# A change to a kernel

A Trainium2 kernel in raw Bass. Each change is traced through the code before it is run; then its result is given, and at the end why.

## The inputs

From the reference program:

~~~python
D_MODEL = 1024
BATCH = 1
SEQ = 256
DEPTH = 2
N_HEADS = 16
QK_NOPE_DIM = 64
QK_ROPE_DIM = 32
QK_DIM = QK_NOPE_DIM + QK_ROPE_DIM
V_HEAD_DIM = 64
Q_LORA_RANK = 384
KV_LORA_RANK = 256
ROPE_THETA = 10000.0
Q_BLOCK = 128
HYENA_WIDTH = 1024
HYENA_ORDER = 2
SHORT_CONV_WIDTH = 3
FILTER_EMB_DIM = 33
FILTER_HIDDEN = 64
DECAY_TARGET = 1e-2
FAST_DECAY_PCT = 0.3
SLOW_DECAY_PCT = 1.5
N_EXPERTS = 16
EC_CAPACITY_FACTOR = 2
EXPERT_FF = 1408
N_BRANCHES = 2
RMS_EPS = 1e-6
COL_Q = 0
COL_KV = COL_Q + Q_LORA_RANK
COL_KROPE = COL_KV + KV_LORA_RANK
COL_HYENA = COL_KROPE + QK_ROPE_DIM
COL_GATE = COL_HYENA + (HYENA_ORDER + 1) * HYENA_WIDTH
IN_COLS = COL_GATE + N_BRANCHES * D_MODEL
kernel_name = "hybrid_mla_hyena_ec_moe_encoder"
~~~

The reference program's inputs, by name, type and shape:

~~~text
x: float32 [1, 256, 1024]
norm1_w: float32 [2, 1024]
w_in: float32 [2, 1024, 5792]
q_a_norm_w: float32 [2, 384]
w_q_b: float32 [2, 384, 1536]
kv_a_norm_w: float32 [2, 256]
w_kv_b: float32 [2, 256, 2048]
q_norm_w: float32 [2, 96]
k_norm_w: float32 [2, 96]
short_conv_w: float32 [2, 3, 3072]
short_conv_b: float32 [2, 3072]
filt_w1: float32 [2, 33, 64]
filt_b1: float32 [2, 64]
filt_freq1: float32 [2, 64]
filt_w2: float32 [2, 64, 64]
filt_b2: float32 [2, 64]
filt_freq2: float32 [2, 64]
filt_w3: float32 [2, 64, 2048]
filt_skip: float32 [2, 2, 1024]
w_attn_branch: float32 [2, 1024, 1024]
w_hyena_branch: float32 [2, 1024, 1024]
w_out: float32 [2, 1024, 1024]
norm2_w: float32 [2, 1024]
router_w: float32 [2, 1024, 16]
expert_w_gate: float32 [2, 16, 1024, 1408]
expert_w_up: float32 [2, 16, 1024, 1408]
expert_w_down: float32 [2, 16, 1408, 1024]
~~~

## The kernel

This version passes the check below. Parts that the changes do not touch are left out, as marked.

~~~python
from contextlib import ExitStack
import concourse.bass as bass
from concourse import mybir
F32 = mybir.dt.float32
ALU = mybir.AluOpType
ACT = mybir.ActivationFunctionType
AX = mybir.AxisListType
ds = bass.ds
P = 128
D, S, DEPTH = 1024, 256, 2
SB, DB = S // P, D // P
NH, NOPE, ROPE, VD = 16, 64, 32, 64
QK = NOPE + ROPE
# ... lines 14 to 18 left out
CAP = 2 * S // E
GROUP = P // CAP
NG = E // GROUP
CT = P // CAP
FB = 3
FT = FB * P
# ... lines 25 to 29 left out
HW = 512
QC = 256
# ... lines 32 to 49 left out
SCR = NF_TILES * D + A_COLS - REGION
# ... lines 51 to 63 left out
C_ID = 0
# ... lines 65 to 82 left out
V_CW = V_KVA + KVB
# ... lines 84 to 87 left out
W_N2, W_RT = 0, DB
EP = 32
W_N = DB + DB * EP
def build(nc, x, vecs, fvecs, qkw_in, consts_in, decay_in, w_lat, w_q_b, units_in,
          filt12, filt3, filt3_next, w_ga, w_gbu, w_down, w_down_last, out):
    with ExitStack() as ctx:
# ... lines 94 to 102 left out
        xt = sb("x", SB * D)
        xnT_t = sb("xnT", DB * S)
# ... lines 105 to 108 left out
        fvec = sb("fvec", W_N)
        qkw = sb("qkw", 2 * QK)
        small = sb("small", 344)
        ps_t = ctx.enter_context(nc.psum_tensor("ps", [P, 8, 512], F32))
        def bank(b, n=512, off=0, rows=P, row0=0):
            return ps_t[row0:row0 + rows, b, off:off + n]
        ident = cst[:, C_ID:C_ID + P]
        x3 = xt[:, :].rearrange("p (b d) -> p b d", b=SB)
        xnT = xnT_t[:, :].rearrange("p (i s) -> p i s", i=DB)
        xn2 = xnT_t[:, :].rearrange("p (b d) -> p b d", b=SB)
        uT = uT_t[:, :].rearrange("p (c s) -> p c s", s=S)
        aT = aT_t[:, :].rearrange("p (i s) -> p i s", s=S)
# ... lines 121 to 123 left out
        k0 = SB * NH * QK
        k4 = R[:, k0:2 * k0].rearrange("p (b h c) -> p b h c", b=SB, h=NH)
        v_t = R[:, 2 * k0:2 * k0 + SB * D].rearrange("p (b c) -> p b c", b=SB)
# ... lines 127 to 129 left out
        h1T = (R[0:64, 10688:10688 + S], xnT_t[0:64, 960:960 + S])
        rr = (R[0:64, 10944:10944 + 768], xnT_t[0:64, 192:960])
        habs = (R[:, 10688:11712], xnT_t[:, 1024:2048])
# ... lines 133 to 142 left out
        hflt = ([W[:, i * 1024:(i + 1) * 1024].rearrange("p (b c) -> p b c", b=SB) for i in range(2)],
                [spec[1][:, 1, 0:SB, HW:D], xnT_t[:, 0:1024].rearrange("p (b c) -> p b c", b=SB)])
# ... lines 145 to 151 left out
        mT = uT_t[:, 2048:4096].rearrange("p (i s) -> p i s", s=S)
# ... lines 153 to 158 left out
        pick = uT_t[:, SCR + 2560 + FT:SCR + 2816 + FT].rearrange("p (b c) -> p b c", b=SB)
# ... lines 160 to 167 left out
        n1 = small[:, 0:4]
        lr = small[:, 4:12]
        r2 = small[:, 340:344]
        ssqk = small[:, 12:76]
        rqk = small[:, 76:140]
        kr = small[:, 140:204].rearrange("p (b t c) -> p b t c", b=SB, t=2)
        krA = small[:, 204:268].rearrange("p (b t c) -> p b t c", b=SB, t=2)
        kss = small[:, 268:270]
        nmax = small[:, 270:274]
        rsum = small[:, 274:278]
# ... lines 178 to 183 stand in the diff
        qsq_rows = uT_t[:, 3072:6144].rearrange("p (r c) -> p r c", c=QK)
        ksq_rows = aT_t[:, :].rearrange("p (r c) -> p r c", c=NOPE)
        pos_flat = late[:, FT + 48:FT + 48 + SB * E]
        sg = [ring[:, M1AT + i * 512:M1AT + (i + 1) * 512] for i in range(3)]
# ... lines 188 to 197 left out
        def unit8(L, n):
            return unit(L, n).rearrange("p (i c) -> p i c", i=DB)
        def second_home(L, e):
            return e % 2 == 1 or (L < DEPTH - 1 and e == E - 2)
        wg_a = (ring[:, GBU:2 * SLOT], region[:, NF_TILES * D:NF_TILES * D + A_COLS])
# ... lines 203 to 205 left out
        wd = R[:, 0:NF_TILES * D].rearrange("p (r d) -> p r d", r=NF_TILES)
        wd_last = R[:, 0:NF_TILES * D].rearrange("p (c r d) -> p c r d", c=D // QC, r=NF_TILES)
        names = """one_dve half_dve consts_in dft_in vec_in fvec_in qkw_in filt_in decay_in wqb_in filt3_in wgbu_in wga_third_in wga_last_in wu_tail_in out_done
        norm1_rms r_dve r2_dve xT_psum xw_dve xw_act r_psum xnT_dve lat_psum lat_rms lat_ready latT_psum latT_dve latT_act
        filt_psum arg_dve sin_act q_psum q_act kv_psum kv_dve ksq_act qkss_dve qkrms_act qw_pool kw_pool rqk_dve qkr_pool qkw_scaled qk_ready
        proj_psum conv_act conv_dve
        qkT_psum qkT_act score_psum max_dve exp_act p_dve pT_psum pT_dve pv_psum oT_act
# ... lines 213 to 219 stand in the diff
        s = {n: sem(n) for n in names}
        x_in = [sem(f"x_in{t}") for t in range(SB)]
        wlat_in = [sem(f"wlat_in{k}") for k in range(2)]
        wd_in = [sem(f"wd_in{b}") for b in range(5)]
# ... lines 224 to 227 left out
        def _(sp):
            for L in range(DEPTH):
                def unit_is_used(n):
                    if n == 0:
                        sp.wait_ge(s["kv_psum"], (L + 1) * 8)
                    elif n < 7:
                        sp.wait_ge(s["proj_psum"], L * 24 + 4 * n)
                    elif n < 11:
                        sp.wait_ge(s["gate_psum"], L * 8 + (4 if n < 9 else 8))
# ... lines 237 to 243 stand in the diff
                else:
                    sp.wait_ge(s["h_dve"], (L + 1) * 4)
                sp.wait_ge(s["up_done"], L * E + FREE)
                for k in range(2):
# ... lines 248 to 260 left out
                sp.wait_ge(s["xs_dve"], L * NG * 4 + FREE)
                sp.dma_start(fvec[:, :], fvecs[L]).then_inc(s["fvec_in"], 16)
# ... lines 263 to 273 left out
                def load_gate_a_second(c0, c1):
                    cols = slice(c0 - NF_TILES * D, c1 - NF_TILES * D)
# ... lines 276 to 283 left out
                def load_down(e):
                    sp.dma_start(R[:, 0:NF_TILES * D], w_down[L * E + e]).then_inc(wd_in[0], 16)
                def load_down_block(e, b, arrived):
                    cols = slice(CT * D * b, CT * D * b + len(TILES[b]) * D)
# ... lines 288 to 322 left out
                load_gate_a_second(NF_TILES * D, 12 * 1024)
                load_gate_a_second(REGION + 2048, REGION + SCR)
                sp.wait_ge(s["lgT_psum"], (L + 1) * SB)
                load_gate_a_second(12 * 1024 + SPARE, REGION - 3072)
                sp.wait_ge(s["xn2_act"], (L + 1) * SB)
# ... lines 328 to 358 left out
            for k, cols in enumerate((slice(0, 2 * QC), slice(2 * QC, 3 * QC), slice(3 * QC, D))):
                sp.wait_ge(s["x_dve"], DEPTH * E * 4 + X_FREE - 2 + k)
                sp.dma_start(out[0, :, cols].rearrange("(b p) d -> p b d", p=P), x3[:, :, cols]).then_inc(s["out_done"], 16)
            sp.wait_ge(s["out_done"], 48)
        @block.gpsimd
        def _(pool):
            def sum_of_halves(L):
                for it in range(4):
                    pool.wait_ge(s["habs_act"], L * 4 + it + 1)
                    nc.gpsimd.tensor_tensor(habs[L][:, 0:HW], habs[L][:, 0:HW], habs[L][:, HW:2 * HW],
                                            ALU.add).then_inc(s["habs_pool"], 1)
            for L in range(DEPTH):
# ... lines 371 to 382 left out
                pool.drain()
# ... lines 384 to 396 left out
        def _(pe):
            mm = nc.tensor.matmul
            tp = nc.tensor.transpose
# ... lines 400 to 406 left out
            def filter_hidden(L, k):
# ... lines 408 to 412 left out
                else:
                    pe.wait_ge(s["consts_in"], 16)
                    pe.wait_ge(s["sin_act"], 2 * L + 1)
                    mm(bank(7, S), w12[L][:, 64:64 + P], h1T[L], start=True, stop=True).then_inc(s["filt_psum"], 1)
# ... lines 417 to 473 left out
            for L in range(DEPTH):
# ... lines 475 to 622 left out
                def z_transposed(it):
# ... lines 624 to 631 left out
                    for par in range(2):
                        for j in range(4):
                            m = tp(bank(par, P, j * P), uT[:, 4 * c + j, par::2], ident)
                    m.then_inc(s["zT_psum"], 1)
                def to_spectrum(it):
# ... lines 637 to 643 left out
                    for f in range(2):
                        for par in range(2):
                            m = mm(bank(2 * f + par, rows=NK), basis(par, f), z_t[:, c, par], start=True, stop=True)
                        m.then_inc(s["zf_psum"], 1)
                def from_spectrum(it):
# ... lines 649 to 651 left out
                    for j in range(4):
                        for par in range(2):
                            for f in range(2):
                                a = C_IF + (2 * par + f) * P
                                m = mm(bank(5 + j // 2, P, (j % 2) * S + par * P), yf[:, 2 * par + f, j * P:(j + 1) * P],
# ... lines 657 to 659 left out
                def branch(i, g):
# ... lines 661 to 670 left out
                    for k in range(DB):
                        m = mm(bank(2 * (i % 2) + 1, S, g * S), unit8(L, n)[:, k, j * P:(j + 1) * P],
                               (uT if g else aT)[:, k], start=k == 0, stop=k == DB - 1)
# ... lines 674 to 727 left out
                def w_out(t, c, k0, k1):
                    if t == 0 and k0 == 0:
                        unit_arrived(L, 15 + c)
                    for k in range(k0, k1):
                        if t == 0 and c == 0 and k == DB - 1:
                            pe.wait_ge(s["merged_dve"], (L + 1) * 8)
                        m = mm(bank(4 + 2 * t + c), mT[:, k, t * P:(t + 1) * P], unit8(L, 15 + c)[:, k],
# ... lines 735 to 755 stand in the diff
                       start=True, stop=True).then_inc(s["lg_psum"], 1)
                pe.wait_ge(s["merged_dve"], L * 8 + 7)
                pe.wait_ge(s["consts_in"], 16)
                w_out(0, 0, 0, DB)
                w_out(0, 1, 0, DB)
# ... lines 761 to 778 stand in the diff
                    t, c = k // 2, k % 2
                    return mm(bank(4 + k), ident, x3[:, t, c * HW:(c + 1) * HW], start=True, stop=False)
                held(0)
                busy(3)
                pe.wait_ge(s["aff_dve"], (L + 1) * SB)
                for t in range(SB):
                    m = tp(bank(0, P, t * P, rows=E), aff[:, t], ident)
# ... lines 786 to 792 left out
                for t in range(SB):
                    m = tp(bank(1, E, t * E), work[:, t * P:(t + 1) * P], ident[0:E, 0:E])
                m.then_inc(s["leftT_psum"], 1)
                busy(1)
                pe.wait_ge(s["dft_in"], 16)
                pe.wait_ge(s["picked_dve"], L + 1)
                tri = cst[:, C_TRI:C_TRI + P]
                mm(bank(0, SB * E, S), tri, picked, start=True, stop=False)
                mm(bank(0, E, S + E), ones.to_broadcast([P, P]), picked[:, 0:E], start=False,
# ... lines 802 to 808 stand in the diff
                    def picked_rows(b):
                        if b >= 2:
# ... lines 811 to 816 stand in the diff
                    picked_rows(0)
                    picked_rows(1)
                    if g:
                        picked_rows(2)
                        picked_rows(3)
                    for q in range(GROUP):
                        e = g * GROUP + q
                        n = L * E + e
                        def product(b, w, i):
                            for j in range(CT):
# ... lines 827 to 829 left out
                                m = mm(bank(b, QW[j], rows=CAP, row0=CAP * j), xs[:, i, q * CAP:(q + 1) * CAP],
# ... lines 831 to 842 left out
                        if L == DEPTH - 1 and last and q == GROUP - 1:
                            pe.wait_ge(s["wga_last_in"], 16)
                        pe.wait_ge(s["sil_act"], n + FREE)
                        for i in range(DB):
# ... lines 847 to 849 left out
                            if q == 0 and i % 2 == 0:
                                pe.wait_ge(s["xs_dve"], 4 * (L * NG + g) + i // 2 + 1 + FREE)
# ... lines 852 to 860 left out
                        for i in range(1, DB):
                            if last and q == GROUP - 1 and i == UP_TAIL:
# ... lines 863 to 872 left out
                        for t in range(SB):
                            m = tp(bank(0 if e < HELD else 4, P, t * P), gsel[:, t], ident)
                        m.then_inc(s["gselT_psum"], 1)
                        pe.wait_ge(s["hid_dve"], n + 1 + FREE)
                        for b in range(FB):
                            r = CAP * len(TILES[b])
                            m = tp(bank(1 if e < HELD else 5, r, b * P), hid_e[0:r, b * P:(b + 1) * P], ident[0:r, 0:r])
                        m.then_inc(s["hT_psum"], 1)
                        if last and L < DEPTH - 1:
                            filter_ahead(L + 1, ahead[1], n)
                            if q < GROUP - 1:
# ... lines 884 to 888 left out
                        if last and q == GROUP - 1:
# ... lines 890 to 893 left out
                        for b in range(FB):
                            for c in range(2):
                                for j in range(len(TILES[b])):
                                    m = mm(bank(c, rows=CAP, row0=CAP * j),
# ... lines 898 to 911 left out
                def to_tokens(n, k, t, c):
                    if n - L * E < HELD:
                        mm(bank(4 + k), gselT[:, t * P:(t + 1) * P], o_sb[:, c * 512:(c + 1) * 512],
# ... lines 915 to 917 left out
                    mm(bank(6 + k % 2), gselT[:, t * P:(t + 1) * P], o_sb[:, c * 512:(c + 1) * 512],
                       start=True, stop=True).then_inc(s["y2_psum"], 1)
                def last_output(n):
                    def tiles(c, r0, r1):
                        for r in range(r0, r1):
                            b, j = r // CT, r % CT
                            m = mm(bank(5 - c % 2, QC, rows=CAP, row0=CAP * j), hT[:, b * P + CAP * j:b * P + CAP * (j + 1)],
# ... lines 925 to 967 left out
        def _(act):
            af = nc.scalar.activation
            def conv(L, b):
                ch = uT_block(b)
                act.wait_ge(s["proj_psum"], L * 24 + b + 1)
                af(uT[:, ch], bank(b % 2, S), ACT.Identity, bias=vec[:, V_CB + ch:V_CB + ch + 1],
                   scale=vec[:, V_CW + 24 + ch:V_CW + 25 + ch]).then_inc(s["conv_act"], 1)
# ... lines 975 to 982 left out
            for L in range(DEPTH):
# ... lines 984 to 1003 left out
                act.drain()
                af(n1[:, 2:4], n1[:, 0:2], ACT.Sqrt, bias=eps, scale=1.0 / D).then_inc(s["norm1_rms"], 1)
# ... lines 1006 to 1011 left out
                def hidden_sine(M, k):
                    act.wait_ge(s["arg_dve"], 2 * M + k + 1)
                    if k == 0:
                        m = af(h1T[M], rr[M][:, 2 * S:3 * S], ACT.Sin)
                    elif M > 0:
                        for n in range(2):
                            m = af(h2T[M][64 * n:64 * (n + 1)], rr[M][:, 2 * S:3 * S], ACT.Sin)
                    else:
                        for t in range(SB):
                            m = af(h2T[M][64 * t:64 * (t + 1)], rr[M][:, 2 * S + t * P:2 * S + (t + 1) * P], ACT.Sin)
                    m.then_inc(s["sin_act"], 1)
                def abs_h(M, it):
# ... lines 1024 to 1026 left out
                    af(habs[M].rearrange("p (b c) -> p b c", b=SB), hflt[M][it % 2], ACT.Abs).then_inc(s["habs_act"], 1)
                def odd_filter(M, it, banks):
                    n, c = it // 2, it % 2
                    for f in range(2):
                        act.wait_ge(s["dft_psum"], M * 8 + 2 * it + f + 1)
                        af(spec[M][0:NK, n, 2 + f, c * HW:(c + 1) * HW], bank(banks[f] + 1, rows=NK),
                           ACT.Copy).then_inc(s["hodd_act"], 1)
# ... lines 1034 to 1037 left out
                for t in range(SB):
                    af(uT_t[:, t * KSC:t * KSC + QR], bank(4 + 2 * t, QR), ACT.Square, accum_out=lr[:, t:t + 1])
                    af(uT_t[:, t * KSC + QR:t * KSC + QR + KVR], bank(5 + 2 * t, KVR), ACT.Square,
                       accum_out=lr[:, 2 + t:3 + t])
                act.wait_ge(s["r2_dve"], L + 1)
                act.drain()
                for k in range(4):
                    m = af(lr[:, 4 + k:5 + k], lr[:, k:k + 1], ACT.Sqrt, bias=eps, scale=r2[:, k:k + 1])
# ... lines 1046 to 1048 left out
                af(latT[:, 2], bank(3, S), ACT.Copy, scale=vec[:, V_QA + 2:V_QA + 3])
                af(latT[:, 3], bank(3, S, S), ACT.Copy, scale=vec[:, V_KVA:V_KVA + 1]).then_inc(s["latT_act"], 1)
# ... lines 1051 to 1054 left out
                for g in range(6):
                    t, c = g // 3, g % 3
                    act.wait_ge(s["q_psum"], L * 6 + g + 1)
                    af(qsq_flat[:, g * 512:(g + 1) * 512], bank((3 + g) % 7), ACT.Square)
                    af(q_t[:, t, c * 512:(c + 1) * 512], bank((3 + g) % 7), ACT.Copy).then_inc(s["q_act"], 1)
                    if L == 0 and g == 3:
                        hidden_sine(0, 1)
                for t in range(SB):
                    act.wait_ge(s["kv_dve"], L * 8 + 4 * t + 2)
                    af(ksq[:, t], k4[:, t, :, 0:NOPE], ACT.Square).then_inc(s["ksq_act"], 1)
# ... lines 1065 to 1067 left out
                af(rqk[:, :], ssqk[:, :], ACT.Sqrt, bias=eps, scale=1.0 / QK).then_inc(s["qkrms_act"], 1)
# ... lines 1069 to 1071 left out
                for h in range(NH + 1):
                    if h < NH:
                        act.wait_ge(s["qkT_psum"], L * NH + h + 1)
                        af(qkT[0:QK, h % 2], bank(2, rows=QK), ACT.Copy).then_inc(s["qkT_act"], 1)
                        act.wait_ge(s["max_dve"], L * NH + h + 1)
                        for t in range(SB):
                            c = 2 * (h % 2) + t
                            m = af(p_t[:, h % 2, t], bank(3 + h % 2, S, t * S), ACT.Exp, bias=nmax[:, c:c + 1],
                                   accum_out=rsum[:, c:c + 1])
                        m.then_inc(s["exp_act"], 1)
                        conv(L, next(blocks))
                    if h >= 1 and h % 2 == 0:
                        g = h - 1
                        act.wait_ge(s["pv_psum"], L * (NH // 2) + g // 2 + 1)
                        af(aT[:, g // 2], bank(7, S), ACT.Copy).then_inc(s["oT_act"], 1)
                def sigmoids(i, dst, b):
                    act.wait_ge(s["gate_psum"], L * 8 + i + 1)
                    af(dst, bank(b), ACT.Sigmoid).then_inc(s["sig_act"], 1)
                sigmoids(0, sg[0], 2)
                def z_out(it):
                    act.wait_ge(s["zT_psum"], L * 4 + it + 1)
                    for par in range(2):
                        m = af(z_t[:, it % 2, par], bank(par), ACT.Copy)
                    m.then_inc(s["z_act"], 1)
                def odd_z(it):
                    if it >= 1:
                        act.wait_ge(s["prod_dve"], L * 4 + it)
                    for f in range(2):
                        act.wait_ge(s["zf_psum"], L * 8 + 2 * it + f + 1)
                        af(ab[:, 2 + f], bank(2 * f + 1, rows=NK), ACT.Copy).then_inc(s["odd_act"], 1)
# ... lines 1102 to 1116 left out
                odd_z(2)
                sigmoids(4, sg[4], 7)
                z_out(3)
                sigmoids(5, sg[5], 7)
                odd_z(3)
# ... lines 1122 to 1131 stand in the diff
                def root(t):
                    af(n2[:, 2 + t:3 + t], n2b[:, t:t + 1], ACT.Sqrt, bias=n2[:, 2 + t:3 + t],
                       scale=1.0 / D).then_inc(s["norm2_rms"], 1)
                def scaled_copies(t, b):
                    act.wait_ge(s["xn2T_psum"], L * 8 + 4 * t + b + 1)
                    for i in (2 * b, 2 * b + 1):
                        m = af(aT[:, i, t * P:(t + 1) * P], bank(b, P, (i % 2) * S + t * P), ACT.Copy,
                               scale=fvec[:, W_N2 + i:W_N2 + i + 1])
                    m.then_inc(s["xn2T_act"], 1)
                def normed(t):
                    act.wait_ge(s["n2_dve"], L * SB + t + 1)
                    af(xn2[:, t], x3[:, t], ACT.Copy, scale=n2[:, t:t + 1]).then_inc(s["xn2_act"], 1)
                load_sqrt_table()
                squares(0, 0)
                act.wait_ge(s["fvec_in"], 16 * (L + 1))
                mean_of_first(0)
                squares(0, 1)
                root(0)
                scaled_copies(0, 1)
                scaled_copies(0, 3)
                normed(0)
# ... lines 1153 to 1161 stand in the diff
                       scale=n2[:, t:t + 1], accum_out=lmax[:, 2 + t:3 + t]).then_inc(s["lexp_act"], 1)
                normed(1)
                def filter_ahead(M, k):
                    if k < 2:
                        hidden_sine(M, k)
# ... lines 1167 to 1171 left out
                def expert(e, last, ahead=(), held=False):
# ... lines 1173 to 1175 left out
                    af(sil[:, 0:2 * P], bank(2, 2 * P), ACT.Silu)
                    af(sil[0:ROWS_LAST, 2 * P:FT], bank(2, P, 2 * P, rows=ROWS_LAST),
# ... lines 1178 to 1185 left out
                    af(gselT, bank(0 if held else 4, S), ACT.Copy).then_inc(s["gselT_act"], 1)
                    if ahead:
                        filter_ahead(L + 1, ahead[1])
                    if last:
                        act.wait_ge(s["o_quarter_psum"], L * 3 + 1)
                        af(o_sb[:, 0:QC], bank(5, QC), ACT.Copy).then_inc(s["o_first_act"], 1)
# ... lines 1192 to 1194 left out
                        af(o_sb[:, 3 * QC:D], bank(4, QC), ACT.Copy).then_inc(s["o_act"], 1)
                    else:
                        act.wait_ge(s["o_psum"], n + 1 + FREE)
                        af(o_sb[:, 0:512], bank(0), ACT.Copy).then_inc(s["o_act"], 1)
# ... lines 1199 to 1215 left out
        def _(dve):
            tt, ts, stt = nc.vector.tensor_tensor, nc.vector.tensor_scalar, nc.vector.scalar_tensor_tensor
            recip, copy, reduce = nc.vector.reciprocal, nc.vector.tensor_copy, nc.vector.tensor_reduce
            def conv(L, b):
# ... lines 1220 to 1222 left out
                stt(uT[:, ch, 1:S], bank(pb, S - 1), vec[:, V_CW + ch:V_CW + ch + 1], uT[:, ch, 1:S],
                    ALU.mult, ALU.add)
                dve.drain()
                stt(uT[:, ch, 0:S - 1], bank(pb, S - 1, 1), vec[:, V_CW + 48 + ch:V_CW + 49 + ch],
                    uT[:, ch, 0:S - 1], ALU.mult, ALU.add).then_inc(s["conv_dve"], 1)
            def sine_argument(L, k):
# ... lines 1229 to 1231 left out
                ts(a, bank(7, S, rows=64), vec[0:64, c:c + 1], vec[0:64, c + 1:c + 2], ALU.add, ALU.mult)
                dve.drain()
                ts(turns, a, 1.0 / TWO_PI, ROUND, ALU.mult, ALU.add)
                dve.drain()
                ts(turns, turns, ROUND, None, ALU.subtract)
                dve.drain()
                src = a
                for part in TWO_PI_PARTS:
                    stt(rest, turns, -part, src, ALU.mult, ALU.add)
                    dve.drain()
                    src = rest
                ts(rest, rest, PI_BELOW, -PI_BELOW, ALU.min, ALU.max).then_inc(s["arg_dve"], 1)
            def decayed(L, it):
# ... lines 1245 to 1251 left out
                for t in range(SB):
                    m = tt(hflt[L][c][:, t], bank(t), decay[L][:, t, c * HW:(c + 1) * HW], ALU.mult)
                m.then_inc(s["h_dve"], 1)
            def filter_parts(L, it, banks, sums):
                n, c = it // 2, it % 2
                cs = slice(c * HW, (c + 1) * HW)
                for f in range(2):
                    dve.wait_ge(s["hodd_act"], L * 8 + 2 * it + f + 1)
                    even, odd = bank(banks[f], rows=NK), spec[L][0:NK, n, 2 + f, cs]
                    tt(spec[L][0:NK, n, f, cs], even, odd, ALU.add)
                    tt(odd, even, odd, ALU.subtract).then_inc(s["spec_dve"], 1)
# ... lines 1263 to 1265 left out
                dve.drain()
                recip(hinv[:, k:k + 4], hsum[:, k:k + 4])
                tt(hskip[:, k:k + 4], hsum[:, k:k + 4], vec[:, V_SKIP + k:V_SKIP + k + 4], ALU.mult)
                dve.drain()
# ... lines 1270 to 1279 left out
            def rope(T, A, B, cos, sin, swap=None):
# ... lines 1281 to 1283 left out
                dve.drain()
                tt(T[:, :, 0], A[:, :, 0], B[:, :, 0], ALU.subtract)
                tt(T[:, :, 1], A[:, :, 1], B[:, :, 1], ALU.add)
            nc.vector.memset(small[:, 338:339], 1.0).then_inc(s["one_dve"], 1)
# ... lines 1288 to 1291 left out
            for L in range(DEPTH):
# ... lines 1293 to 1299 left out
                dve.drain()
# ... lines 1301 to 1309 left out
                dve.drain()
                lr_kt = lr[:, 0:4].rearrange("p (k t) -> p k t", t=SB)
                tt(lr_kt, lr_kt, n1[:, 0:2].unsqueeze(1).to_broadcast([P, 2, SB]), ALU.mult)
                dve.drain()
# ... lines 1314 to 1323 left out
                ts(latT[:, 4], bank(4, S), vec[:, V_KVA + 1:V_KVA + 2], None, ALU.mult).then_inc(s["latT_dve"], 1)
# ... lines 1325 to 1329 left out
                ts(qkw[:, 0:QK], qkw[:, 0:QK], QK ** -0.5, None, ALU.mult).then_inc(s["qkw_scaled"], 1)
# ... lines 1331 to 1336 left out
                dve.drain()
                reduce(kss, krA2, AX.X, ALU.add)
                dve.drain()
# ... lines 1340 to 1361 left out
                dve.drain()
# ... lines 1363 to 1368 left out
                dve.drain()
                for t in range(SB):
                    conv(L, 2 + 2 * t)
                    rk = rqk[:, 32 + 16 * t:48 + 16 * t]
                    if t == 0:
# ... lines 1374 to 1376 left out
                        tt(k4[:, 0, :, 0:NOPE], k4[:, 0, :, 0:NOPE], rk.unsqueeze(2).to_broadcast([P, NH, NOPE]),
                           ALU.mult)
                    conv(L, 3 + 2 * t)
                    tt(k4[:, t, :, NOPE:QK], kr2[:, t].unsqueeze(1).to_broadcast([P, NH, ROPE]),
# ... lines 1381 to 1386 left out
                    dve.drain()
# ... lines 1388 to 1391 left out
                for h in range(NH + 1):
                    g = h - 1
                    if h >= 1:
# ... lines 1395 to 1397 left out
                        dve.drain()
                        for t in range(SB):
                            m = ts(p_t[:, g % 2, t], p_t[:, g % 2, t], rsum[:, c + t:c + t + 1], None, ALU.mult)
# ... lines 1401 to 1419 left out
                def sums(it):
                    dve.drain()
                    for f in range(2):
                        dve.wait_ge(s["odd_act"], L * 8 + 2 * it + f + 1)
                        even, odd = bank(2 * f, rows=NK), ab[:, 2 + f]
                        tt(ab[:, f], even, odd, ALU.add)
                        tt(odd, even, odd, ALU.subtract).then_inc(s["b_dve"], 1)
                def products(it):
                    n, c = it // 2, it % 2
                    filt = spec[L][0:NK, n, :, c * HW:(c + 1) * HW]
                    by_part = [t.rearrange("p (k f) c -> p f k c", f=2) for t in (filt, ab, terms)]
                    filt_f, ab_f, terms_f = [[t[:, f] for f in range(2)] for t in by_part]
                    dve.drain()
                    tt(terms[:, :], ab[:, :], filt, ALU.mult)
                    dve.drain()
                    for f in range(2):
                        tt(ab_f[f], ab_f[f], filt_f[1 - f], ALU.mult)
                    dve.drain()
                    tt(terms_f[0], terms_f[0], terms_f[1], ALU.subtract)
                    dve.drain()
                    tt(terms_f[1], ab_f[0], ab_f[1], ALU.add).then_inc(s["prod_dve"], 1)
                def spectrum(it):
                    dve.drain()
                    if it >= 1:
                        dve.wait_ge(s["y_psum"], L * 8 + 2 * it)
                    for par, op in enumerate((ALU.add, ALU.subtract)):
                        m = tt(yf[:, 2 * par:2 * par + 2], terms[:, 0:2], terms[:, 2:4], op)
                    m.then_inc(s["yf_dve"], 1)
                def gate_z(it):
                    n, c = it // 2, it % 2
                    for jj in range(2):
                        dve.wait_ge(s["y_psum"], L * 8 + 2 * it + jj + 1)
                        b0 = 4 * c + 2 * jj
                        for r in range(2):
                            k = n * DB + b0 + r
                            in_time = uT[:, b0 + r].rearrange("p (m two) -> p m two", two=2)
                            stt(in_time, in_time, hskip[:, k:k + 1],
                                bank(5 + jj, S, r * S).rearrange("p (two m) -> p m two", two=2), ALU.mult, ALU.add)
                        dve.drain()
# ... lines 1459 to 1479 left out
                for i in range(DB):
                    dve.wait_ge(s["sig_act"], L * 8 + i + 1)
                    dve.wait_ge(s["branch_psum"], L * 8 + i + 1)
                    gm = gm_t[:, i % 2]
                    tt(gm, sg[i], bank(2 * (i % 2) + 1), ALU.mult)
                    dve.drain()
# ... lines 1486 to 1494 stand in the diff
                        m = ts(aT[:, i, t * P:(t + 1) * P], bank(b, P, (i % 2) * S + t * P),
                               fvec[:, W_N2 + i:W_N2 + i + 1], None, ALU.mult)
                    m.then_inc(s["xn2T_dve"], 1)
                def logits_by_k(t):
                    dve.wait_ge(s["lgT_psum"], L * SB + t + 1)
                    copy(lgT[:, t * P:(t + 1) * P], bank(4, P, t * P)).then_inc(s["lgT_dve"], 1)
                def inverse_norm(t):
                    dve.wait_ge(s["norm2_rms"], L * SB + t + 1)
                    recip(n2[:, t:t + 1], n2[:, 2 + t:3 + t]).then_inc(s["n2_dve"], 1)
                def largest(t):
                    dve.wait_ge(s["lg_psum"], L * SB + t + 1)
                    reduce(lmax[:, t:t + 1], bank(5 + t, E, t * E), AX.X, ALU.max, negate=True)
                    dve.drain()
                    tt(lmax[:, t:t + 1], lmax[:, t:t + 1], n2[:, t:t + 1], ALU.mult).then_inc(s["lmax_dve"], 1)
                def affinities(t):
                    dve.wait_ge(s["lexp_act"], L * SB + t + 1)
                    recip(lmax[:, 2 + t:3 + t], lmax[:, 2 + t:3 + t])
                    dve.drain()
                    ts(aff[:, t], aff[:, t], lmax[:, 2 + t:3 + t], None, ALU.mult).then_inc(s["aff_dve"], 1)
                dve.wait_ge(s["fvec_in"], 16 * (L + 1))
                x_mid(0)
                x_mid(1)
                x_mid(2)
                scaled_copies(0, 0)
                scaled_copies(0, 2)
# ... lines 1520 to 1528 stand in the diff
                affinities(0)
                affinities(1)
                dve.wait_ge(s["affT_psum"], L + 1)
                left = bank(0, S, rows=E)
                for _ in range(CAP // 8):
                    nc.vector.max(top8, left)
                    dve.drain()
                    m = nc.vector.match_replace(work, top8, left, -1.0)
                    dve.drain()
                    left = work
                m.then_inc(s["left_dve"], 1)
                dve.wait_ge(s["leftT_psum"], L + 1)
                ts(picked, bank(1, SB * E), 0.0, None, ALU.is_lt).then_inc(s["picked_dve"], 1)
                dve.wait_ge(s["rank_psum"], L + 1)
                dve.drain()
                tt(pos_flat, picked, bank(0, SB * E, S), ALU.mult)
# ... lines 1545 to 1555 stand in the diff
                               fvec[:, W_N2 + 2 * b:W_N2 + 2 * b + 2].unsqueeze(2).to_broadcast([P, 2, P]),
                               ALU.mult).then_inc(s["xs_dve"], 1)
                    for q in range(GROUP):
                        e = g * GROUP + q
                        n = L * E + e
                        for t in range(SB):
                            m = ts(gsel[:, t], cst[:, C_IOTA:C_IOTA + P], pos[:, t, ds(e, 1)],
                                   aff[:, t, ds(e, 1)], ALU.is_equal, ALU.mult)
# ... lines 1564 to 1568 left out
                        tt(hid_e[:, 0:2 * P], sil[:, 0:2 * P], bank(3, 2 * P), ALU.mult)
                        tt(hid_e[0:ROWS_LAST, 2 * P:FT], sil[0:ROWS_LAST, 2 * P:FT],
# ... lines 1571 to 1576 left out
                        if last and q == GROUP - 1:
# ... lines 1578 to 1581 left out
                        for k in range(4):
# ... lines 1583 to 1586 left out
                            xc = x3[:, t, c * 512:(c + 1) * 512]
                            if held:
                                copy(xc, bank(4 + k)).then_inc(s["x_dve"], HELD)
                            else:
                                tt(xc, xc, bank(6 + k % 2), ALU.add).then_inc(s["x_dve"], 1)
                def last_output(n):
                    def added(c):
                        dve.wait_ge(s["y2_psum"], n * 4 + c + 1)
                        xc = x3[:, :, c * QC:(c + 1) * QC]
                        tt(xc, xc, bank(6 + c % 2).rearrange("p (t c) -> p t c", t=SB), ALU.add).then_inc(s["x_dve"], 1)
# ... lines 1597 to 1604 left out
                with dve.Fori(1, NG - 1) as g:
                    group(g, False)
                group(NG - 1, True)
def constants():
# ... lines 1609 to 1640 left out
    delta = np.abs(np.linspace(low, high, D, dtype=f32))
    decay = np.exp(-tau[:, None] * delta[None]).astype(f32)
    decay = np.ascontiguousarray(decay[half_order].reshape(SB, P, D).transpose(1, 0, 2))
    return c, decay
def kernel(**inputs):
# ... lines 1646 to 1656 left out
    small = np.zeros((DEPTH, P, 4), np.float32)
    for i, name in enumerate(("filt_b1", "filt_freq1", "filt_b2", "filt_freq2")):
        small[:, 0:64, i] = a[name]
    vecs = np.concatenate([cols(a["norm1_w"]), cols(a["q_a_norm_w"]), cols(a["kv_a_norm_w"]),
                           cols(a["short_conv_w"].reshape(DEPTH, -1)), cols(a["short_conv_b"]),
                           cols(a["filt_skip"].reshape(DEPTH, -1)), small], 2)
# ... lines 1663 to 1706 left out
~~~

## The check

Each version is built for the chip and then run in the instruction-level simulator with its race detector on. The run must end, and the outputs must be finite and agree with the reference within bounds. A version can fail by a data race, a semaphore race, a deadlock, NaN or inf, wrong values, a read of memory that it has not written, or a refusal by the build. The simulator fills memory that was never written with NaN and refuses most reads of bytes that still belong to an earlier tile.

## Change 1, to the kernel above

~~~diff
--- before.py
+++ after.py
@@ -178,6 +178,7 @@
         n2 = small[:, 278:282]
         lmax = small[:, 282:286]
         kt = small[:, 286:288]
+        n2c = small[:, 286:287]
         n2b = small[:, 336:338]
         hsum, hinv, hskip = small[:, 288:304], small[:, 304:320], small[:, 320:336]
         krB = uT_t[:, 2600:2664].rearrange("p (b t c) -> p b t c", b=SB, t=2)
@@ -213,7 +214,7 @@
         f3_psum h_dve habs_act habs_pool dft_psum hsum_psum hodd_act spec_dve
         zT_psum z_act zf_psum odd_act b_dve prod_dve yf_dve y_psum post_dve
         gate_psum branch_psum sig_act merged_dve
-        wout_psum xmid_dve n2_dve norm2_rms xn2_act xn2T_psum xn2T_dve xn2T_act lgT_psum lgT_dve lg_psum lmax_dve lexp_act
+        wout_psum xmid_dve n2_dve norm2_rms xn2_act xn2T_psum xn2T_dve xn2T_act xn2T_last_dve lgT_psum lgT_dve lg_psum lmax_dve lexp_act
         aff_dve affT_psum left_dve leftT_psum picked_dve rank_psum x_held_psum wu_x_in
         pick_dve xs_psum xs_dve gsel_dve gselT_psum gselT_act gate_rows gate_a gate_done up_done sil_act hid_dve hT_psum hT_dve
         o_quarter_psum o_psum o_act o_first_act o_dve o_second_dve y2_psum x_dve""".split()
@@ -237,7 +238,7 @@
                     elif n < 15:
                         sp.wait_ge(s["branch_psum"], L * 8 + (4 if n < 13 else 8))
                     else:
-                        sp.wait_ge(s["wout_psum"], L * 4 + (3 if n == 15 else 4))
+                        sp.wait_ge(s["wout_psum"], L * 5 + (3 if n == 15 else 5))
                 if L == 0:
                     for t in range(SB):
                         sp.dma_start(x3[:, t], x[0, t * P:(t + 1) * P]).then_inc(x_in[t], 16)
@@ -735,21 +736,36 @@
                                start=k == 0, stop=k == DB - 1)
                     if k1 == DB:
                         m.then_inc(s["wout_psum"], 1)
+                def w_out_last(h, k0, k1):
+                    for k in range(k0, k1):
+                        m = mm(bank(7 - h, S), mT[:, k, P:2 * P], unit8(L, 16)[:, k, h * S:(h + 1) * S],
+                               start=k == 0, stop=k == DB - 1)
+                    if k1 == DB:
+                        m.then_inc(s["wout_psum"], 1)
+                def last_transposed(h):
+                    pe.wait_ge(s["xmid_dve"], L * 5 + 4 + h)
+                    for i in (4 + 2 * h, 5 + 2 * h):
+                        m = tp(bank(2 + h, P, i % 2 * S + P), x3[:, 1, i * P:(i + 1) * P], ident)
+                    m.then_inc(s["xn2T_psum"], 1)
                 def x_transposed(t, c):
-                    pe.wait_ge(s["xmid_dve"], L * 4 + 2 * t + c + 1)
+                    pe.wait_ge(s["xmid_dve"], L * 5 + 2 * t + c + 1)
                     for b in (2 * c, 2 * c + 1):
                         for i in (2 * b, 2 * b + 1):
                             m = tp(bank(b, P, i % 2 * S + t * P), x3[:, t, i * P:(i + 1) * P], ident)
                         m.then_inc(s["xn2T_psum"], 1)
-                def logits_by_k(t):
-                    for i in range(DB):
+                def logits_by_k(t, i0, i1):
+                    for i in range(i0, i1):
                         if i % 4 == 0:
                             pe.wait_ge(s["xn2T_dve"], 4 * L + 2 * t + 1 + i // 4)
+                        if i == 0 or (i == 4 and t == 0) or (i == 6 and t == 1):
                             pe.wait_ge(s["xn2T_act"], 4 * L + 2 * t + 1 + i // 4)
+                        if i == 7 and t == 1:
+                            pe.wait_ge(s["xn2T_last_dve"], L + 1)
                         m = mm(bank(4, P, t * P, rows=EP, row0=EP * (i % 4)),
                                fvec[:, W_RT + i * EP:W_RT + (i + 1) * EP], aT[:, i, t * P:(t + 1) * P],
                                start=i < 4, stop=i >= 4)
-                    m.then_inc(s["lgT_psum"], 1)
+                    if i1 == DB:
+                        m.then_inc(s["lgT_psum"], 1)
                 def logits(t):
                     pe.wait_ge(s["lgT_dve"], 2 * L + t + 1)
                     mm(bank(5 + t, E, t * E), lgT[:, t * P:(t + 1) * P], cst[:, C_SUM:C_SUM + E],
@@ -761,18 +777,22 @@
                 w_out(1, 0, 0, DB)
                 x_transposed(0, 0)
                 x_transposed(0, 1)
-                w_out(1, 1, 0, 3)
+                w_out_last(0, 0, 4)
                 pe.wait_ge(s["fvec_in"], 16 * (L + 1))
-                logits_by_k(0)
+                logits_by_k(0, 0, DB)
                 x_transposed(1, 0)
-                w_out(1, 1, 3, 6)
+                w_out_last(0, 4, DB)
                 logits(0)
-                w_out(1, 1, 6, DB)
-                x_transposed(1, 1)
+                w_out_last(1, 0, 4)
+                last_transposed(0)
+                w_out_last(1, 4, 6)
+                logits_by_k(1, 0, 6)
+                w_out_last(1, 6, DB)
+                last_transposed(1)
                 def busy(count):
                     for _ in range(count):
                         mm(bank(3, P), ident, ident, start=True, stop=True)
-                logits_by_k(1)
+                logits_by_k(1, 6, DB)
                 busy(1)
                 logits(1)
                 def held(k):
@@ -802,7 +822,6 @@
                    stop=True).then_inc(s["rank_psum"], 1)
                 busy(4)
                 def group(g, last):
-                    pe.wait_ge(s["pick_dve"], L * NG + g + 1)
                     pe.wait_ge(s["xn2_act"], (L + 1) * SB)
                     pe.wait_ge(s["o_act"], L * E + g * GROUP + FREE)
                     pe.wait_ge(s["o_dve"], L * E + g * GROUP + FREE)
@@ -811,6 +830,8 @@
                             pe.wait_ge(s["xs_dve"], 4 * (L * NG + g) + b - 1 + FREE)
                         for i in (2 * b, 2 * b + 1):
                             for t in range(SB):
+                                if i == 0:
+                                    pe.wait_ge(s["pick_dve"], 2 * (L * NG + g) + t + 1)
                                 m = mm(bank(b % 2, P, (i % 2) * P), xn2[:, t, i * P:(i + 1) * P], pick[:, t],
                                        start=t == 0, stop=t == SB - 1)
                         m.then_inc(s["xs_psum"], 1)
@@ -1122,10 +1143,21 @@
                 for i in range(6, DB):
                     sigmoids(i, sg[i], 7)
                 def squares(t, c):
-                    act.wait_ge(s["xmid_dve"], L * 4 + 2 * t + c + 1)
+                    act.wait_ge(s["xmid_dve"], L * 5 + 2 * t + c + 1)
                     af(xnT_t[:, D + c * HW:D + (c + 1) * HW], x3[:, t, c * HW:(c + 1) * HW], ACT.Square,
                        accum_out=(n2, n2b)[c][:, t:t + 1])
                     act.drain()
+                def last_squares(h):
+                    act.wait_ge(s["xmid_dve"], L * 5 + 4 + h)
+                    af(xnT_t[:, D + HW + h * S:D + HW + (h + 1) * S], x3[:, 1, HW + h * S:HW + (h + 1) * S], ACT.Square,
+                       accum_out=(n2c, n2b[:, 1:2])[h])
+                    act.drain()
+                def mean_of_third_quarter():
+                    af(n2[:, 3:4], n2c, ACT.Identity, bias=n2[:, 3:4], scale=1.0 / D)
+                    act.drain()
+                def last_copy():
+                    act.wait_ge(s["xn2T_psum"], L * 8 + 8)
+                    af(aT[:, 6, P:S], bank(3, P, P), ACT.Copy, scale=fvec[:, W_N2 + 6:W_N2 + 7]).then_inc(s["xn2T_act"], 1)
                 def mean_of_first(t):
                     af(n2[:, 2 + t:3 + t], n2[:, t:t + 1], ACT.Identity, bias=eps, scale=1.0 / D)
                     act.drain()
@@ -1153,9 +1185,11 @@
                 squares(1, 0)
                 mean_of_first(1)
                 scaled_copies(1, 1)
-                squares(1, 1)
+                last_squares(0)
+                mean_of_third_quarter()
+                last_copy()
+                last_squares(1)
                 root(1)
-                scaled_copies(1, 3)
                 for t in range(SB):
                     act.wait_ge(s["lmax_dve"], L * SB + t + 1)
                     af(aff[:, t], bank(5 + t, E, t * E), ACT.Exp, bias=lmax[:, t:t + 1],
@@ -1486,9 +1520,17 @@
                     tt(mT[:, i], gm[:, 0:S], gm[:, S:2 * S], ALU.add).then_inc(s["merged_dve"], 1)
                 def x_mid(k):
                     t, c = k // 2, k % 2
-                    dve.wait_ge(s["wout_psum"], L * 4 + k + 1)
+                    dve.wait_ge(s["wout_psum"], L * 5 + k + 1)
                     xc = x3[:, t, c * 512:(c + 1) * 512]
                     tt(xc, xc, bank(4 + k), ALU.add).then_inc(s["xmid_dve"], 1)
+                def x_mid_last(h):
+                    dve.wait_ge(s["wout_psum"], L * 5 + 4 + h)
+                    xc = x3[:, 1, HW + h * S:HW + (h + 1) * S]
+                    tt(xc, xc, bank(7 - h, S), ALU.add).then_inc(s["xmid_dve"], 1)
+                def last_copy():
+                    dve.wait_ge(s["xn2T_psum"], L * 8 + 8)
+                    ts(aT[:, 7, P:S], bank(3, P, S + P), fvec[:, W_N2 + 7:W_N2 + 8], None,
+                       ALU.mult).then_inc(s["xn2T_last_dve"], 1)
                 def scaled_copies(t, b):
                     dve.wait_ge(s["xn2T_psum"], L * 8 + 4 * t + b + 1)
                     for i in (2 * b, 2 * b + 1):
@@ -1520,9 +1562,11 @@
                 inverse_norm(0)
                 logits_by_k(0)
                 scaled_copies(1, 0)
+                x_mid_last(0)
+                scaled_copies(1, 2)
                 largest(0)
-                x_mid(3)
-                scaled_copies(1, 2)
+                x_mid_last(1)
+                last_copy()
                 inverse_norm(1)
                 logits_by_k(1)
                 largest(1)
@@ -1545,11 +1589,10 @@
                 dve.drain()
                 def group(g, last, first=False):
                     for t in range(SB):
-                        m = tt(pick[:, t].rearrange("p (q c) -> p q c", q=GROUP),
+                        tt(pick[:, t].rearrange("p (q c) -> p q c", q=GROUP),
                                cst[:, C_IOTA:C_IOTA + P].rearrange("p (q c) -> p q c", q=GROUP),
                                pos[:, t, ds(g * GROUP, GROUP)].unsqueeze(2).to_broadcast([P, GROUP, CAP]),
-                               ALU.is_equal)
-                    m.then_inc(s["pick_dve"], 1)
+                               ALU.is_equal).then_inc(s["pick_dve"], 1)
                     for b in range(4):
                         dve.wait_ge(s["xs_psum"], 4 * (L * NG + g) + b + 1)
                         tt(xs[:, 2 * b:2 * b + 2], bank(b % 2, S).rearrange("p (i c) -> p i c", i=2),
~~~

### Trace

1. Hunks in order.
- New view `n2c = small[:, 286:287]`, the first column of `kt`.
- New semaphore `xn2T_last_dve`.
- SP wait on `wout_psum`: `L*5 + (3 or 5)`.
- PE: `w_out_last(h)` into `bank(7-h, S)`; `last_transposed(h)` into bank `2+h`; `xmid_dve` base `L*5`; `logits_by_k` split with changed waits.
- PE order changed at the end of the out-projection.
- PE group: `pick_dve` wait moved inside `picked_rows`, per `t`.
- ACT: `last_squares`, `mean_of_third_quarter`, `last_copy` (reads bank 3, writes `aT[:, 6, P:S]`).
- ACT order changed; `scaled_copies(1, 3)` removed.
- DVE: `x_mid_last`, `last_copy` (reads bank 3, writes `aT[:, 7, P:S]`).
- DVE order changed; `x_mid(3)` removed.
- DVE group: `pick_dve` incremented once per `t`.

2. Counts per layer. `wout_psum`: w_out(0,0), (0,1), (1,0), last(0), last(1) give 1..5. SP's n=15 wait of 3 follows w_out(1,0), the last user of unit 15; 5 follows the last user of unit 16. `xmid_dve`: x_mid 0,1,2, x_mid_last 0,1 give 1..5. `xn2T_psum`: 2+2+2 from `x_transposed`, 7 from last_transposed(0), 8 from last_transposed(1); base `L*8` holds. `xn2T_dve`: (0,0),(0,2),(1,0),(1,2) give 4. `xn2T_act`: (0,1),(0,3),(1,1), last_copy give 4. For L=1 the bases are 5, 5, 8, 4, 4. Each semaphore has one incrementing engine.

3. Waits in `logits_by_k`, L=0. t=0: i=0 waits dve 1, act 1; i=4 waits dve 2, act 2, as before. t=1: i=0 waits dve 3, act 3 (aT 0..3); i=4 waits dve 4 (aT 4,5 from scaled_copies(1,2), which waits `xn2T_psum` 7); i=6 waits `4L+2+1+6//4` = 4, ACT's last_copy; i=7 waits `xn2T_last_dve` 1. Every `aT` block has its writer behind a wait.

4. Does the split accumulation survive? Bank 4, t=1: i=0..3 start in four different quadrants, i=4..7 add. Between the two halves PE writes banks 6 and 3 only. `w_out_last(0)` (bank 7) is interleaved with banks 4, 0, 1; `w_out_last(1)` (bank 6) with banks 2 and 4. No foreign start lands on an open bank.

5. Bank 6 reuse by `w_out_last(1, 0, 4)`. DVE x_mid(2) reads `bank(6)`; PE's `x_transposed(1, 0)` waits `xmid_dve` 3 earlier in program order, so the read is finished. DVE x_mid_last(1) reads bank 6 after `wout_psum` 5. `logits(1)` then writes `bank(6, E, E)` after `lgT_dve` 2, which DVE raises after x_mid_last(1); PE has also waited `xmid_dve` 5. Closed. Bank 7: x_mid_last(0) reads after `wout_psum` 4, and held(3) comes after PE's wait on 4.

6. Bank 4 read by DVE `logits_by_k(0)` against PE `logits_by_k(1,0,6)`: `logits(0)` waits `lgT_dve` 1 in between. Bank 5: largest(0) reads after `lg_psum` 1; PE writes bank 5 next in the held part, after `aff_dve`.

7. Bank 2 and 3 writes. last_transposed(0) writes bank 2 columns 128..255 and 384..511; the earlier reader, DVE scaled_copies(0,2), was awaited at t=0, i=4. last_transposed(1) writes bank 3; ACT scaled_copies(0,3) was awaited as `xn2T_act` 2.

8. Bank 3 reads. In the passing code each bank had one reader: DVE banks 0 and 2, ACT banks 1 and 3. Now ACT reads `bank(3, P, P)` (columns 128..255) and DVE reads `bank(3, P, S + P)` (columns 384..511), both on all 128 partitions, and both wait on the same value: `wait_ge(s["xn2T_psum"], L * 8 + 8)`. Does anything order one after the other? DVE before its last_copy waits `wout_psum` 5, `lg_psum` 1, `xn2T_psum` 7 and 8; its latest knowledge of ACT comes through PE's wait on `xn2T_act` 3, raised before ACT's last_copy. ACT before its last_copy waits `xmid_dve` 4; through `xn2T_psum` 8 it knows `xmid_dve` 5, raised before DVE's last_copy. ACT is idle by then, since last_squares(0) needs only `xmid_dve` 4, and DVE is idle after x_mid_last(1). Both engines are released by one increment. The Trainium skill, "PSUM — Partial Sum Buffer", states that a ScalarE read with a VectorE read on one bank and quadrant collides, also at disjoint columns. This is an unordered pair on bank 3, in layer 0.

9. Is such a pair already in the printed passing code? Filter and spectrum stages split the bank of the even part to DVE and the bank of the odd part to ACT with waits; `largest` and the Exp on bank `5+t` are ordered by `lmax_dve`; `conv` lines that would order ACT and DVE are left out. No printed line shows an unordered read pair being accepted.

10. `busy(1)` writes bank 3 after `logits_by_k(1, 6, DB)`, which waited for both last copies. Closed by those two waits.

11. Norm value for t=1. squares(1,0) gives `n2[:,1]`; mean_of_first(1) sets `n2[:,3]` = sum/D + eps; last_squares(0) accumulates columns 512..767 into `n2c`, drains; mean_of_third_quarter adds `n2c/D`; last_squares(1) puts 768..1023 in `n2b[:,1]`; root(1) adds it and takes the root. All 1024 columns are counted, with drains between dependent steps. `n2c` is written before it is read. The users of `kt` are left out; the order against them is not shown.

12. Scratch output of `last_squares`: `xnT_t` columns 1536..1791 and 1792..2047, inside the 2048 columns and the same bytes squares(0,1) wrote on the same engine with a drain. normed(1) overwrites them after `n2_dve` 2.

13. Deadlock? PE last_transposed(0) needs `xmid_dve` 4: DVE reaches x_mid_last(0) after scaled_copies(1,0) (psum 5) and `wout_psum` 4, both earlier on PE. scaled_copies(1,2) needs 7, then PE's i=4 is met. ACT last_copy needs 8, which needs `xmid_dve` 5; DVE passes largest(0) (`logits(0)` earlier) and `wout_psum` 5. inverse_norm(1) needs root(1), reached after ACT's last_copy. No cycle.

14. `pick_dve`: two increments per group; PE waits `2(L·NG+g)+t+1`. E=16, CAP=32, GROUP=4, NG=4: g=0 waits 1, 2; g=2 waits 5, 6; L=1, g=3 waits 15, 16. The wait at i=0 sits in picked_rows(0), called first. Were another printed wait on `pick_dve` present it would need rescaling; none is printed. The first matmul still follows `xn2_act`, `o_act`, `o_dve`.

15. Weighing. Counts, values and accumulation groups close, and no cycle appears. The one open finding is step 8: ACT and DVE read PSUM bank 3 with no order between them, on every schedule, at the end of layer 0's out-projection. The forecast is a PSUM bank conflict reported as a data race; the remaining chance of a pass lies in the detector treating read pairs at disjoint columns as harmless.

Verdict before the run: it fails with a data race (chance of passing: 25 in 100).

### Result

The version failed with a data race.

~~~text
PsumBankConflict: PSUM bank conflict (core 0): Activation READ(ps) and the earlier DVE READ(ps) both use PSUM bank 3, partitions 0-31, and nothing orders them: the earlier instruction is DVE instruction #351 and engine Activation is only synchronized with DVE instructions through #350.
Prior Instruction I-8251 : DVE TensorScalarPtr wait:S[xn2T_psum]>=8 out=[dt.float32@region_set+17792:[[27136, 128], [1, 128]]] in=[dt.float32@ps_set+1920:[[4096, 128], [1, 128]], dt.float32@fvec_set+7:[[264, 128], [1, 1]]] op0=AluOpType.mult reverse0=False op1=AluOpType.bypass reverse1=False apply_transpose=False is_tensor_scalar_addr=False is_scalar_tensor_tensor=False is_tensor_tensor_scan=False negate_second_output=False  update:S[xn2T_last_dve]++1
Current Instruction I-7156 : ACT Activation wait:S[xn2T_psum]>=8 out=[dt.float32@region_set+17536:[[27136, 128], [1, 128]]] in=[dt.float32@ps_set+1664:[[4096, 128], [1, 128]], 0, dt.float32@fvec_set+6:[[264, 128], [1, 1]], 0] func=ActivationFunctionType.Copy  update:S[xn2T_act]++1
~~~

## Trying a fix

Step 8 found this: I-8251 is DVE's `last_copy`, offset 1920; I-7156 is ACT's, offset 1664, both in bank 3, ACT knowing DVE only through #350. An order or separate banks would repair it; bank 2, already released by DVE, keeps the copies parallel.

~~~diff
--- before.py
+++ after.py
@@ -746,5 +746,5 @@
                     pe.wait_ge(s["xmid_dve"], L * 5 + 4 + h)
                     for i in (4 + 2 * h, 5 + 2 * h):
-                        m = tp(bank(2 + h, P, i % 2 * S + P), x3[:, 1, i * P:(i + 1) * P], ident)
+                        m = tp(bank(3 if i == 6 else 2, P, i % 2 * S + P), x3[:, 1, i * P:(i + 1) * P], ident)
                     m.then_inc(s["xn2T_psum"], 1)
                 def x_transposed(t, c):
@@ -1530,5 +1530,5 @@
                 def last_copy():
                     dve.wait_ge(s["xn2T_psum"], L * 8 + 8)
-                    ts(aT[:, 7, P:S], bank(3, P, S + P), fvec[:, W_N2 + 7:W_N2 + 8], None,
+                    ts(aT[:, 7, P:S], bank(2, P, S + P), fvec[:, W_N2 + 7:W_N2 + 8], None,
                        ALU.mult).then_inc(s["xn2T_last_dve"], 1)
                 def scaled_copies(t, b):
~~~

Block 7 goes to bank 2, whose DVE reads PE awaited as `xn2T_dve` 4 at i=4; ACT keeps bank 3 alone. PE awaits both copies before reusing either bank, and no count changes. The new write to bank 2 hits no open group. Left-out users of `kt`, `xmid_dve`, `wout_psum` or `pick_dve` could still hide a fault, but a pass is much likelier. Chance of passing: 86 in 100.

The patched version passed the check.

The pass confirms that splitting blocks 6 and 7 over banks 3 and 2 closes the conflict, and that the left-out users named in the forecast raise no fault in the simulator; the patched version was not run on a chip. The patch cures the fault and gives up no part of the change. ACT's `last_copy` could instead wait for `xn2T_last_dve`, at the price of the overlap of the two copies.

## Why change 1 failed

The deciding rule comes from the Trainium skill, "PSUM — Partial Sum Buffer": a ScalarE read and a VectorE read on one bank and quadrant collide even at disjoint columns. A chip would be harmed when the reads overlap, with status 1004 and wrong data read; not run on a chip. In the original kernel `scaled_copies(1, 3)` on ACT read both halves of that bank, so this stage had one reader there.

The trace in hindsight. Step 8 decided it and holds.

The result settles the doubt in step 15: the detector refuses a read pair at disjoint columns of one bank. Step 11 left the order against the users of `kt` open on left-out lines, step 9 the `conv` order, and step 14 any unprinted `pick_dve` wait. The patched version keeps all three unchanged and passes, so in the simulator they raise no fault. The trace named no second fault, and the runs show none.

To carry over. When PSUM evacuation is split between ScalarE and VectorE, check the bank and quadrant each reads, not the columns: two readers that nothing orders need different banks, different quadrants, or a wait, direct or through another engine, that puts one after the other.
